# A change to a kernel

A Trainium2 kernel in raw Bass. Each change is traced through the code before it is run; then its result is given, and at the end why.

## The inputs

From the reference program:

~~~python
D_MODEL = 1024
BATCH = 1
SEQ = 512
DEPTH = 1
CHUNK = 64
MIX_WIDTH = D_MODEL
ATTN_WIDTH = MIX_WIDTH // 2
ATTN_HEAD_DIM = 64
ATTN_HEADS = ATTN_WIDTH // ATTN_HEAD_DIM
ATTN_KV_HEADS = max(1, ATTN_HEADS // 4)
ATTN_GROUP = ATTN_HEADS // ATTN_KV_HEADS
WINDOW = 128
WIN_CHUNKS = WINDOW // CHUNK
DN_WIDTH = MIX_WIDTH - ATTN_WIDTH
DN_HEAD_DIM = 128
DN_HEADS = DN_WIDTH // DN_HEAD_DIM
DN_CONV_WIDTH = 4
N_EXPERTS = 32
TOP_K = 4
D_FF = D_MODEL
SWIGLU_LIMIT = 7.0
SWIGLU_ALPHA = 1.702
MOE_BLOCK = 128
NORM_EPS = 1e-6
IN_SIZES = (ATTN_HEADS * ATTN_HEAD_DIM, ATTN_KV_HEADS * ATTN_HEAD_DIM, ATTN_KV_HEADS * ATTN_HEAD_DIM,
            DN_WIDTH, DN_WIDTH, DN_WIDTH, DN_WIDTH, DN_HEADS, DN_HEADS)
IN_WIDTH = sum(IN_SIZES)
IN_SPLITS = tuple(int(s) for s in np.cumsum(IN_SIZES)[:-1])
kernel_name = "hybrid_swa_sink_gdn_moe_block"
_drawn_inputs = setup_inputs
def setup_inputs(seed: int = 0) -> dict:
    key = jax.random.key(seed)
    ks = jax.random.split(key, 18)
    f32 = jnp.float32
    L = DEPTH
    nrm = lambda k, s: jax.random.normal(k, s, f32)
    x = nrm(ks[0], (BATCH, SEQ, D_MODEL))
    norm_mix_w = 1.0 + 0.02 * nrm(ks[1], (L, D_MODEL))
    w_in = nrm(ks[2], (L, D_MODEL, IN_WIDTH)) * D_MODEL ** -0.5
    attn_q_norm_w = 1.0 + 0.02 * nrm(ks[3], (L, ATTN_HEAD_DIM))
    attn_k_norm_w = 1.0 + 0.02 * nrm(ks[4], (L, ATTN_HEAD_DIM))
    attn_sinks = 0.5 * nrm(ks[5], (L, ATTN_HEADS))
    dn_conv_w = nrm(ks[6], (L, DN_CONV_WIDTH, 3 * DN_WIDTH)) * DN_CONV_WIDTH ** -0.5
    dn_a_log = jnp.log(jax.random.uniform(ks[7], (L, DN_HEADS), f32, 1.0, 16.0))
    dt = jnp.exp(jax.random.uniform(ks[8], (L, DN_HEADS), f32, math.log(1e-3), math.log(1e-1)))
    dn_dt_bias = dt + jnp.log(-jnp.expm1(-dt))
    dn_out_norm_w = 1.0 + 0.02 * nrm(ks[9], (L, DN_HEAD_DIM))
    w_out = nrm(ks[10], (L, MIX_WIDTH, D_MODEL)) * MIX_WIDTH ** -0.5
    norm_ffn_w = 1.0 + 0.02 * nrm(ks[11], (L, D_MODEL))
    router_w = nrm(ks[12], (L, D_MODEL, N_EXPERTS)) * D_MODEL ** -0.5
    router_b = 0.01 * nrm(ks[13], (L, N_EXPERTS))
    expert_w_gate_up = nrm(ks[14], (L, N_EXPERTS, D_MODEL, 2 * D_FF)) * D_MODEL ** -0.5
    expert_b_gate_up = 0.01 * nrm(ks[15], (L, N_EXPERTS, 2 * D_FF))
    expert_w_down = nrm(ks[16], (L, N_EXPERTS, D_FF, D_MODEL)) * D_FF ** -0.5
    expert_b_down = 0.01 * nrm(ks[17], (L, N_EXPERTS, D_MODEL))
    return {"x": x, "norm_mix_w": norm_mix_w, "w_in": w_in, "attn_q_norm_w": attn_q_norm_w,
            "attn_k_norm_w": attn_k_norm_w, "attn_sinks": attn_sinks, "dn_conv_w": dn_conv_w,
            "dn_a_log": dn_a_log, "dn_dt_bias": dn_dt_bias, "dn_out_norm_w": dn_out_norm_w,
            "w_out": w_out, "norm_ffn_w": norm_ffn_w, "router_w": router_w, "router_b": router_b,
            "expert_w_gate_up": expert_w_gate_up, "expert_b_gate_up": expert_b_gate_up,
            "expert_w_down": expert_w_down, "expert_b_down": expert_b_down}
def setup_inputs(seed=0):
    import zlib
    import numpy as np
    out = dict(_drawn_inputs(seed))
    spreads = {}
    factors = {'attn_q_norm_w': 5.147,
     'attn_k_norm_w': 6.252,
     'attn_sinks': 8.0,
     'expert_b_gate_up': 8.0,
     'expert_b_down': 8.0,
     'dn_out_norm_w': 2.697,
     'router_b': 3.101}
    for name, (base, spread) in spreads.items():
        noise = np.random.default_rng([zlib.crc32(name.encode()), seed]).standard_normal(out[name].shape)
        drawn = base * np.exp(spread * noise) if base else spread * noise
        out[name] = __import__('jax').numpy.asarray(drawn.astype(out[name].dtype))
    for name, factor in factors.items():
        out[name] = (out[name] * factor).astype(out[name].dtype)
    return out
~~~

## The kernel

This version passes the check below. Parts that the changes do not touch are left out, as marked.

~~~python
from contextlib import ExitStack
import numpy as np
import concourse.bass as bass
from concourse import mybir
from concourse.alu_op_type import AluOpType as ALU
ACT = mybir.ActivationFunctionType
AX = mybir.AxisListType
F32 = mybir.dt.float32
I32 = mybir.dt.int32
U32 = mybir.dt.uint32
P = 128
D = 1024
S = 512
NT = S // P
KD = D // P
# ... lines 16 to 19 left out
HD = 4
NE, TOPK = 32, 4
EPS = 1e-6
BT = 32
MAXB = S * TOPK // BT + NE
QW = 256
HALF = BT // 2
QH = QW // 2
KP = 6
MOST = 20
COLS = S + BT
# ... lines 31 to 39 left out
def hybrid_block(nc, x, norm_mix_w, w_in, qn_w, kn_w, sinks, conv_w, a_log, dt_bias, out_norm_w, w_out,
                 norm_ffn_w, router_w, router_b, w_gu, b_gu, w_dn, b_dn, out):
    ctx = ExitStack()
    with ctx:
# ... lines 44 to 46 left out
        def S_(name):
            if name not in sems:
                sems[name] = ctx.enter_context(nc.semaphore(name))
            return sems[name]
        WE = [sb("W0", 24576), sb("W1", 24576)]
        W0, W1 = WE
        GUW = [w[:, 0:16384].rearrange("p (k n) -> p k n", k=KD) for w in WE]
        DNW = [w[:, 16384:24576].rearrange("p (k n) -> p k n", k=KD) for w in WE]
        ident = sb("ident", P)
        XG = sb("XG", QW)
        XT = sb("XT", 2 * P)
        SIG = sb("SIG", QW)
        AT = sb("AT", 2 * P)
        GUT = sb("GU", 2 * QW)
        GU = GUT[:, :].rearrange("p (g n) -> p g n", g=2)
        BGU = sb("BGU", 2 * QW)
        RAW = sb("RAW", 2 * QH)
        RAWP = [RAW[:, QH * p:QH * p + QH] for p in range(2)]
        HTS = sb("HTS", (KD - KP) * S)[:, :].rearrange("p (k n) -> p k n", k=KD - KP)
        ACC = sb("ACC", KD * COLS)
        ACCV = ACC[:, :].rearrange("p (k n) -> p k n", k=KD)
        YTV = ACCV[:, :, S:COLS]
        LATE = sb("LATE", MAXB + 3 + 2 * NE)
        GATEB = LATE[:, 0:MAXB + 1]
        ORDER = LATE[:, MAXB + 1:MAXB + 1 + NE].bitcast(I32)
        LASTB = LATE[:, MAXB + 1 + NE:MAXB + 2 + 2 * NE].bitcast(I32)
        MARK = LATE[:, MAXB + 2 + 2 * NE:MAXB + 3 + 2 * NE]
        TOK = sb("TOK", 2 * BT, I32)
        GATE = ACCV[:, 0, S:S + NT * TOPK]
        SSH, RSH, FWT = ACCV[:, 1, S:S + 4], ACCV[:, 1, S + 4:S + 8], ACCV[:, 1, S + 8:S + 16]
        SM = ACC[:, 6 * COLS + 96:7 * COLS - BT]
# ... lines 78 to 88 left out
        NGC = small(200, 16)
        EG, EGD, EGL = small(280, 16), small(296, 16), small(312, 16)
        SSK, SCQ2, RSK, SCQ = [small(328 + 16 * i, 16) for i in range(4)]
        SB = small(216, 16)
# ... lines 93 to 98 left out
        UT = W0[:, 4096:8192].rearrange("p (k n) -> p k n", k=KD)
        SL = [W0[:, 8192 + i * KD * SLABW:8192 + (i + 1) * KD * SLABW].rearrange("p (k n) -> p k n", k=KD) for i in range(NSL)]
# ... lines 101 to 115 left out
        CAT = W1[:, 20480:24576].rearrange("p (k n) -> p k n", k=KD)
# ... lines 117 to 122 left out
        B = [dict(VA=OB[:, c, :], KA=slot(W1, 22528 + 512 * c), KAT=slot(W1, 12288 + 512 * c), LT=slot(W1, 14336 + 512 * c),
# ... lines 124 to 141 left out
        ZNW = W0[:, 23856:23984]
# ... lines 143 to 147 left out
        RW = W0[:, 23296:23552].rearrange("p (k n) -> p k n", k=KD)
# ... lines 149 to 153 left out
        RT = W0[:, 20480:22272]
        OH = RT[:, 0:512].rearrange("p (t k e) -> p t k e", t=NT, k=TOPK)
        MASK = RT[:, 512:640].rearrange("p (t e) -> p t e", t=NT)
        IO32 = RT[:, 640:672]
        IOB = RT[:, 800:800 + MAXB + 1]
        ONE32 = RT[:, 900:932]
        STRU = RT[:, 932:1060]
        ONER = RT[:, 1060:1188]
        TOKM = RT[:, 1188:1192]
        PRE = RT[:, 1428:1556].rearrange("p (t e) -> p t e", t=NT)
        BLKI, TPOS, BLK = RT[:, 1196:1212].bitcast(I32), RT[:, 1212:1228], RT[:, 1228:1244]
        RKI = RT[:, 1276:1292].bitcast(I32)
        NBF, BEF, BSF = [RT[:, 1292 + 32 * i:1324 + 32 * i] for i in range(3)]
        NBI = RT[:, 1388:1420].bitcast(I32)
        SEL = AT[:, 0:P].rearrange("p (t m) -> p t m", t=NT)
        RANK0 = RT[:, 1748:1752]
        KEY, K8, KI8 = RT[:, 672:704], RT[:, 704:712], RT[:, 712:720].bitcast(U32)
        FEW, TOTAL = RT[:, 720:721], RT[:, 721:722]
        MOVED, NBZ, AFTER = RT[:, 724:756], RT[:, 764:796], RT[:, 1752:1784]
        GSUM, GREC = RT[:, 1420:1424], RT[:, 1424:1428]
        BASE = RT[:, 1620:1748].rearrange("p (t e) -> p t e", t=NT)
        LISTS = W0[:, 22272:24080]
        OHB = LISTS[:, 0:512].rearrange("p (t k e) -> p t k e", t=NT, k=TOPK)
        B1 = LISTS[:, 0:NT * TOPK * (MAXB + 1)].rearrange("p (t k b) -> p t k b", t=NT, k=TOPK)
# ... lines 178 to 184 stand in the diff
        XTV = XT[:, :].rearrange("p (c f) -> p c f", c=NC)
        ATV = AT[:, :].rearrange("p (c f) -> p c f", c=NC)
        PS = [ctx.enter_context(nc.psum_tensor(f"PS{i}", [P, 512], F32))[:, :] for i in range(2)]
        HTP = ctx.enter_context(nc.psum_tensor("HTP", [P, KP, 512], F32))
        PS += [HTP[:, i, :] for i in range(KP)]
        PSC = HTP[:, 2:4, :]
        PA = PS[0:2]
        TA, TB, AO, XP = PS[2], PS[3], PS[6], PS[7]
        RANKS = PS[0][:, 0:NT * NE].rearrange("p (t e) -> p t e", t=NT)
        COUNT = PS[1][:, 480:480 + NE]
        XSP = PS[1][:, 0:QW]
        LISTL, TOKL, GATEL = [PS[1][0:MAXB + 1, a:b] for a, b in ((256, 320), (256, 288), (288, 320))]
        GATEP = PS[1][:, 320:320 + MAXB + 1]
        LGP = [PS[5][:, 0:NE], PS[4][:, 0:NE]]
        GPS, DPS, YG = PS[0], PS[1][:, 0:QW], PS[1][:, QW:2 * QW]
        DPE = PS[7][:, 0:QW]
        GATED, UP = GU[:, 0, :], GU[:, 1, :]
        ACTV = GATED.rearrange("p (f c) -> p c f", c=NC)
        OP = [W0[:, D * t:D * t + D] for t in range(NT)]
        OPS = [PS[i] for i in (2, 3, 4, 5)]
        def bc(v, n):
            a = v.shape[1]
            return v.rearrange("p (a o) -> p a o", o=1).to_broadcast([P, a, n])
        def bm(v, a):
# ... lines 209 to 215 left out
        def within(i, most, why):
            return i if isinstance(i, int) else nc.s_assert_within(i, 0, most, skip_runtime_bounds_check_because=why)
        def tokens_of(engine, i, first, count):
            at = within(i, MAXB, "no routing gives more than MAXB blocks, and one is gathered behind them")
            row = TOK[i:i + 1, first:first + count] if isinstance(i, int) else bass.at_runtime_partition(TOK[0:1, first:first + count], at)
            return nc.values_load_multi_w_load_instructions(row, engines=[engine], min_val=0, max_val=COLS - 1 if first < BT else S - 1,
                                                            skip_runtime_bounds_check_because="a token, or a column behind the last one")[1]
# ... lines 223 to 227 left out
        def _(sp):
            def gu_bias(e, p):
                for q in range(4):
                    sp.dma_start(RAWP[p][q:P:32, :],
                                 b_gu[e].rearrange("(g j h n) -> g h j n", g=2, j=4, h=2)[q // 2, q % 2]).then_inc(S_(f"bias_in{p}"), 16)
            def dn_bias(e, p):
                for h in range(2):
                    sp.dma_start(RAWP[p][4 + h:P:32, :].rearrange("j (c x) -> j c x", c=4),
                                 b_dn[e].rearrange("(h c j x) -> h j c x", h=2, c=4, j=4)[h]).then_inc(S_(f"bias_in{p}"), 16)
            def gu_part(e, p, parts, through=None):
                for q in parts:
                    if through is not None:
# ... lines 240 to 242 left out
            def dn_part(e, p, parts, through=None):
                for q in parts:
                    if through is not None:
# ... lines 246 to 309 left out
            gu_part(0, 0, [3])
            sp.wait_ge(S_("masks"), 2)
            for p in range(2):
                gu_bias(p, p)
                dn_bias(p, p)
            sp.wait_ge(S_("att_proj"), 2 * NT)
            dn_part(0, 0, [0])
            sp.wait_ge(S_("uw_ps"), 2 * NT)
            gu_part(0, 0, [0])
            sp.wait_ge(S_("kv_ps"), NT - 1)
            gu_part(0, 0, [1])
            sp.wait_ge(S_("vnew"), NT - 1)
            sp.wait_ge(S_("o_ps"), 1)
            gu_part(0, 0, [2])
            sp.wait_ge(S_("o_ps"), NT)
            sp.wait_ge(S_("dn_out"), NT)
            gu_part(1, 1, [3])
            dn_part(1, 1, [0])
            sp.wait_ge(S_("outproj"), 2 * NT)
            gu_part(1, 1, [0])
            dn_part(1, 1, [1])
            sp.wait_ge(S_("hn_ready"), NT)
            sp.wait_ge(S_("ht_ps"), 2 * NT)
            gu_part(1, 1, [2])
            sp.wait_ge(S_("xs_ps"), 1)
# ... lines 335 to 341 stand in the diff
                e = sp.value_load(ORDER[0:1, bass.ds(at, 1)], min_val=0, max_val=NE - 1)
                gu_part(e, p, range(4), through)
                sp.wait_ge(S_("bdn_spread"), through)
                gu_bias(e, p)
                dn_bias(e, p)
                dn_part(e, p, range(2), through)
            with sp.Fori(1, NE // 2) as r:
                reload(2 * r, 0)
                reload(2 * r + 1, 1)
            for t in range(NT):
                sp.wait_ge(S_("op_a"), t + 1)
                sp.dma_start(out[t * P:(t + 1) * P, 0:512], OP[t][:, 0:512]).then_inc(S_("out_done"), 16)
                sp.wait_ge(S_("op_v"), t + 1)
                sp.dma_start(out[t * P:(t + 1) * P, 512:D], OP[t][:, 512:D]).then_inc(S_("out_done"), 16)
            sp.wait_ge(S_("out_done"), 32 * NT)
        @block.gpsimd
        def _(g):
            g.memset(XG[:, :], 0.0).then_inc(S_("p_a"), 1)
            g.memset(ident[:, :], 0.0).then_inc(S_("p_a"), 1)
            g.memset(ONES, 1.0).then_inc(S_("masks"), 1)
            g.memset(RAW[:, :], 0.0).then_inc(S_("masks"), 1)
            g.memset(TRIU, 1.0).then_inc(S_("p_a"), 1)
            g.memset(NEGM, 0.0).then_inc(S_("p_a"), 1)
            g.wait_ge(S_("p_a"), 4)
            g.affine_select(out=ident[:, :], in_=ident[:, :], compare_op=ALU.not_equal, fill=1.0, base=0,
# ... lines 367 to 397 left out
            g.memset(SYT, 0.0).then_inc(S_("t_zero"), 1)
            g.wait_ge(S_("t_zero"), NT + 1)
            g.memset(SYT[:, 0:256:17], 1.0).then_inc(S_("t_zero"), 1)
            q_decayed(3)
            corner_masked(2)
            corner_masked(3)
            g.wait_ge(S_("dn_out"), NT)
            g.memset(PRE[:, 0, :], 0.0).then_inc(S_("consts"), 1)
            g.iota(TOKM, pattern=[[P, NT]], base=-S, channel_multiplier=1, allow_small_or_imprecise_dtypes=True).then_inc(S_("consts"), 1)
            g.iota(IO32, pattern=[[1, 32]], base=0, channel_multiplier=0, allow_small_or_imprecise_dtypes=True).then_inc(S_("consts"), 1)
            g.iota(IOB, pattern=[[1, MAXB + 1]], base=0, channel_multiplier=0, allow_small_or_imprecise_dtypes=True).then_inc(S_("consts"), 1)
            g.memset(ONE32, 1.0).then_inc(S_("consts"), 1)
            g.memset(ONER, 1.0).then_inc(S_("consts"), 1)
            g.memset(STRU, 1.0).then_inc(S_("consts"), 1)
            g.wait_ge(S_("consts"), 7)
            g.affine_select(out=STRU, in_=STRU, compare_op=ALU.is_gt, fill=0.0, base=0,
                            pattern=[[1, P]], channel_multiplier=-1).then_inc(S_("consts"), 1)
            g.wait_ge(S_("mask"), 1)
            g.tensor_copy(PRE[:, 1, :], MASK[:, 0, :]).then_inc(S_("msum"), 1)
            g.wait_ge(S_("mask"), 2)
            g.tensor_tensor(PRE[:, 2, :], MASK[:, 0, :], MASK[:, 1, :], ALU.add).then_inc(S_("msum"), 1)
            g.wait_ge(S_("mask"), 3)
            g.wait_ge(S_("msum"), 2)
            g.tensor_tensor(PRE[:, 3, :], PRE[:, 2, :], MASK[:, 2, :], ALU.add).then_inc(S_("msum"), 1)
# ... lines 422 to 432 stand in the diff
                g.wait_ge(S_("yt_ready"), i + 2)
                if not (isinstance(i, int) and i == 0):
                    g.wait_ge(S_("v_added"), i)
                    g.wait_ge(S_("g_added"), i)
                for m in range(first, BT):
                    col = ACCV[:, :, bass.ds(toks[m - first], 1)]
                    ins = g.tensor_tensor(col, col, YTV[:, :, m:m + 1], ALU.add)
                ins.then_inc(S_("g_added"), 1)
            g.wait_ge(S_("hts"), 2)
            g.wait_ge(S_("tables"), 1)
            gather(1)
            g.wait_ge(S_("tables"), 2)
            ahead = g.value_load(LASTB[0:1, NE:NE + 1], min_val=NE - 3, max_val=MAXB - 3)
            gather(2)
            gather(3)
            add_tokens(0)
            with g.Fori(1, ahead + 1) as i:
                gather(i + 3)
                add_tokens(i)
            with g.Fori(ahead + 1, ahead + 2) as i:
                add_tokens(i)
            with g.Fori(ahead + 2, ahead + 3) as i:
                add_tokens(i, MOST)
        @block.scalar
        def _(a):
# ... lines 458 to 471 left out
            a.activation(AT[:, 0:1], ONES[:, 0:1], ACT.Sqrt)
# ... lines 473 to 519 left out
            def decays(c):
                b = B[c]
                a.wait_ge(S_("dsub"), c + 1)
                for h in range(HD):
                    hs = slice(h * P, (h + 1) * P)
                    ins = a.activation(b["DEC"][:, hs], b["DEC"][:, hs], ACT.Exp, bias=NGC[:, 4 * c + h:4 * c + h + 1])
                ins.then_inc(S_("decay"), 1)
# ... lines 527 to 536 left out
            for i in range(CHU + 2):
# ... lines 538 to 569 left out
                if 10 <= i:
                    hd = i - 10
                    a.wait_ge(S_("st_ps"), 5 + hd)
                    for t in range(NT):
                        ins = a.activation(B[t]["VA"][:, hd * P:(hd + 1) * P], XP[:, t * P:(t + 1) * P], ACT.Copy, scale=SB[:, 4 * t + hd:4 * t + hd + 1])
                    ins.then_inc(S_("tm_evac"), 1)
# ... lines 576 to 595 left out
            for key, factor, count in (("KBEG", EG, NT), ("KTE", EGD, NT - 1)):
                for c in range(count):
                    for h in range(HD):
                        hs = slice(h * P, (h + 1) * P)
                        ins = a.activation(B[c][key][:, hs], B[c]["KA"][:, hs], ACT.Copy, scale=factor[:, 4 * c + h:4 * c + h + 1])
                    ins.then_inc(S_("k_scaled"), 1)
# ... lines 602 to 659 left out
            a.activation(SIG[:, 1:2], ident[:, 0:1], ACT.Exp)
            for k in range(KP, KD):
                a.wait_ge(S_("late_ps"), 1)
                a.activation(HTS[:, k - KP, :], HTP[:, k - 2, :], ACT.Copy).then_inc(S_("hts"), 1)
            a.wait_ge(S_("v_gate"), NT)
            a.activation(GATE[:, :], GATE[:, :], ACT.Exp).then_inc(S_("gexp"), 1)
            a.activation(SIG[:, 0:1], ident[:, 0:1], ACT.Sigmoid)
# ... lines 667 to 669 left out
            def gather(i):
                toks = tokens_of(a.engine, i, BT, BT)
                a.wait_ge(S_("xt_ready"), i)
                for m in range(BT):
                    ins = a.activation(XGK[:, 0:KP, m:m + 1], HTP[:, :, bass.ds(toks[m], 1)], ACT.Copy)
                if not (isinstance(i, int) and i == 1):
                    for m in range(HALF):
                        ins = a.activation(XGK[:, KP:KD, m:m + 1], HTS[:, :, bass.ds(toks[m], 1)], ACT.Copy)
                ins.then_inc(S_("a_gathered"), 1)
            def sigmoid(i):
                a.wait_ge(S_("gate_ready"), i + 1)
                if not (isinstance(i, int) and i == 0):
# ... lines 682 to 684 left out
            a.wait_ge(S_("hts"), 2)
# ... lines 686 to 688 left out
            a.activation(GATEB, GATEP, ACT.Copy).then_inc(S_("lists_done"), 1)
            a.wait_ge(S_("tables"), 2)
            nb = a.value_load(LASTB[0:1, NE - 1:NE], min_val=NE - 1, max_val=MAXB - 1) + 1
# ... lines 692 to 702 left out
        def _(pe):
# ... lines 704 to 706 left out
            def u_transposes(t):
                pe.wait_ge(S_("u_ready"), t + 1)
                for half in range(2):
# ... lines 710 to 712 left out
                    for j in range(4):
                        k = 4 * half + j
                        last = pe.transpose(PS[2 + half][:, j * P:(j + 1) * P], X[:, t, k * P:(k + 1) * P], ident[:, :])
# ... lines 716 to 724 left out
            def tok_unit(n, inside=None):
# ... lines 726 to 732 left out
                for k in range(KD):
                    last = mm(PA[n % 2][:, 0:w], UT[:, k, t * P:(t + 1) * P], SL[s % NSL][:, k, 0:w], k == 0, k == KD - 1)
                    if k == KD // 2 and inside is not None:
# ... lines 736 to 740 left out
            def conv_unit(i):
# ... lines 742 to 745 left out
                for k in range(KD):
                    last = mm(PA[n % 2], SL[s % NSL][:, k, (i % 2) * P:(i % 2) * P + P], UT[:, k, :], k == 0, k == KD - 1)
                last.then_inc(S_("proj_ps"), 1)
            def qk_transposes(t):
# ... lines 750 to 753 left out
                for h in range(4):
                    pe.transpose(TA[:, h * P:(h + 1) * P], q[:, h * P:(h + 1) * P], ident[:, :])
                pe.transpose(TB[:, 0:P], q[:, 512:640], ident[:, :]).then_inc(S_("qk_ps"), 1)
# ... lines 757 to 760 left out
            pe.transpose(XP[:, 0:48], CWR, ident[0:48, 0:48]).then_inc(S_("cw_ps"), 1)
# ... lines 762 to 778 left out
            def turn_keys(c):
# ... lines 780 to 784 left out
                for h in range(HD):
                    last = pe.transpose(PS[4 + c % 2][:, h * P:(h + 1) * P], B[c]["KA"][:, h * P:(h + 1) * P], ident[:, :])
# ... lines 787 to 813 left out
            def turned(i):
# ... lines 815 to 822 left out
                elif 2 <= i:
# ... lines 824 to 833 left out
                    for t in range(NT):
                        last = pe.transpose(XP[:, t * P:(t + 1) * P], ST[u % 2][:, t * P:(t + 1) * P], ident[:, :])
                    last.then_inc(S_("st_ps"), 1)
            for i in range(CHU + 2):
# ... lines 838 to 871 left out
                if 1 <= i <= NCH:
# ... lines 873 to 879 left out
                    for g in range(4):
                        last = pe.transpose(TA[0:k, g * P:(g + 1) * P], PB[n % 2][:, g * P:g * P + k], ident[:, :])
# ... lines 882 to 957 left out
            def dcat(c):
# ... lines 959 to 961 left out
                for h in range(HD):
                    last = pe.transpose(PS[2 + c % 2][:, h * P:(h + 1) * P], OB[:, c, h * P:(h + 1) * P], ident[:, :])
# ... lines 964 to 1015 left out
            def h_transposes(t):
                pe.wait_ge(S_("h_add"), 2 * t + 2)
                pe.wait_ge(S_("dcat"), NT)
                for half in range(2):
                    if t:
                        pe.wait_ge(S_("ht_ready"), 2 * t - 1 + half)
                    for j in range(4):
                        k = 4 * half + j
                        last = pe.transpose(PS[2 + half][:, j * P:(j + 1) * P], H[t][:, k * P:(k + 1) * P], ident[:, :])
                    last.then_inc(S_("ht_ps"), 1)
            def logits(t):
# ... lines 1027 to 1029 left out
                for k in range(KD):
                    last = mm(LGP[t % 2], ACCV[:, k, t * P:(t + 1) * P], RW[:, k, :], k == 0, k == KD - 1)
                last.then_inc(S_("lg_ps"), 1)
            for n in range(2 * NT):
# ... lines 1034 to 1042 left out
                for k in range(4, KD):
                    last = mm(PS[n % 2], CAT[:, k, t * P:(t + 1) * P], WO1[:, k - 4, half * 512:half * 512 + 512], k == 4, k == KD - 1)
# ... lines 1045 to 1054 left out
            def turned_tokens(k, tokens, to):
                for t in tokens:
                    last = pe.transpose(HTP[:, to, t * P:(t + 1) * P], HN[t][:, k:D:KD], ident[:, :])
# ... lines 1058 to 1061 left out
            for k in range(KP, KD):
# ... lines 1063 to 1065 left out
            for k in range(KP, KD):
# ... lines 1067 to 1087 left out
            pe.wait_ge(S_("hts"), 2)
# ... lines 1089 to 1091 left out
            def lists():
                pe.wait_ge(S_("t_ready"), 1)
                pe.wait_ge(S_("tg_ready"), 1)
                for t in range(NT):
                    pe.wait_ge(S_("b1_ready"), t + 1)
                    for k in range(TOPK):
                        at = (t * TOPK + k) * BT
                        last = mm(LISTL.rearrange("b (a m) -> b a m", a=2), B1[:, t, k, :], TG[:, :, at:at + BT],
# ... lines 1100 to 1102 left out
            def gate_up(i, p, rnd, first_of_expert, first):
                pe.wait_ge(S_("xt_ready"), i + 1)
                if not first:
                    pe.wait_ge(S_("gu_evac"), i)
                for k in range(KD):
                    if first_of_expert and k % 2 == 0:
                        pe.wait_ge(S_(f"gu_in{p}{k // 2}"), rnd)
                    for j in range(4):
                        rhs = GUW[p][:, k, :].rearrange("p (g n) -> p g n", g=2)[:, :, j * QW:(j + 1) * QW]
                        last = pe.matmul(GPS[32 * j:32 * j + 32, :].rearrange("p (g n) -> p g n", g=2),
                                         XT[:, 32 * k:32 * k + 32], rhs,
                                         start=(k == 0), stop=(k == KD - 1), tile_position=(0, 32 * j), skip_group_check=True)
                    if k % 2:
                        last.then_inc(S_(f"gu_read{k // 2}" if k < KD - 1 else "gu_ps"), 1)
                    if first and k in between:
                        between[k]()
            def down(i, p, rnd, to=DPS):
                pe.wait_ge(S_("at_ready"), i + 1)
                if to is DPS:
                    pe.wait_ge(S_("yt_ready"), i + 1)
                pe.wait_ge(S_(f"dn_in{p}0"), rnd)
                for k in range(KD):
                    if k == KD // 2:
                        pe.wait_ge(S_(f"dn_in{p}1"), rnd)
                    for j in range(4):
                        rhs = DNW[p][:, k, :].rearrange("p (c q x) -> p q c x", c=KD, q=4)[:, j]
                        last = pe.matmul(to[32 * j:32 * j + 32, :].rearrange("p (c x) -> p c x", c=KD),
                                         AT[:, 32 * k:32 * k + 32], rhs,
                                         start=(k == 0), stop=(k == KD - 1), tile_position=(0, 32 * j), skip_group_check=True)
                    if k == KD // 2 - 1:
                        last.then_inc(S_("dn_read"), 1)
                last.then_inc(S_("d_ps"), 1)
            def more_blocks(e, p, before, rnd, last):
                if last is None:
                    last = pe.value_load(LASTB[0:1, bass.ds(e, 1)], min_val=0, max_val=MAXB - 1)
                with pe.If(last > before + 1):
                    with pe.Fori(before + 2, last + 1) as i:
                        gate_up(i, p, rnd, False, False)
                        down(i - 1, p, rnd)
                return last
            def expert(e, p, before, rnd, prnd, last=None):
                gate_up(before + 1, p, rnd, True, False)
                down(before, 1 - p, prnd)
                return more_blocks(e, p, before, rnd, last)
            gate_up(0, 0, 16, True, True)
            pe.wait_ge(S_("rows4"), 1)
            pe.transpose(GATEP, G4, ident[0:MAXB + 1, 0:MAXB + 1]).then_inc(S_("gl_ps"), 1)
            pe.wait_ge(S_("tables"), 2)
            last = pe.value_load(LASTB[0:1, 0:1], min_val=0, max_val=MAXB - 1)
            with pe.If(last > 0):
                with pe.Fori(1, last + 1) as i:
                    gate_up(i, 0, 16, False, False)
                    down(i - 1, 0, 16)
            with pe.Fori(0, NE // 2 - 1) as r:
                last = pe.value_load(LASTB[0:1, bass.ds(2 * r, 1)], min_val=0, max_val=MAXB - 1)
                last = expert(2 * r + 1, 1, last, (r + 1) * 16, (r + 1) * 16)
                expert(2 * r + 2, 0, last, (r + 2) * 16, (r + 1) * 16)
# ... lines 1160 to 1165 stand in the diff
            pe.wait_ge(S_("v_added"), end + 1)
            pe.wait_ge(S_("g_added"), end + 1)
            for n in range(2 * NT):
                t, half = n // 2, n % 2
                if t >= 2:
                    pe.wait_ge(S_("op_v" if half else "op_a"), t - 1)
                for c in range(4):
                    ins = pe.transpose(OPS[n % 4][:, c * P:(c + 1) * P], ACCV[:, 4 * half + c, t * P:(t + 1) * P], ident[:, :])
                ins.then_inc(S_("op_ps"), 1)
        @block.vector
        def _(v):
            stt, tt, ts = v.scalar_tensor_tensor, v.tensor_tensor, v.tensor_scalar
            chain = [0]
            def link(ins):
                chain[0] += 1
                ins.then_inc(S_("v_chain"), 1)
                v.wait_ge(S_("v_chain"), chain[0])
            v.wait_ge(S_("nw_in"), 16)
            for t in range(NT):
                r = RSX[:, t:t + 1]
                v.wait_ge(S_("ssx"), t + 1)
                ts(SSX[:, t:t + 1], SSX[:, t:t + 1], 1.0 / D, EPS, ALU.mult, ALU.add).then_inc(S_("meansq"), 1)
                v.wait_ge(S_("sqrt"), t + 1)
                link(v.reciprocal(r, r))
# ... lines 1190 to 1212 left out
            for n in range(12, TOKU):
# ... lines 1214 to 1218 left out
                ins = tt(z2, z2, bm(ZNW, 2), ALU.mult)
            ins.then_inc(S_("z_done"), 1)
# ... lines 1221 to 1357 left out
            INV = SYT.rearrange("s (r j) -> s r j", r=16)
            for k in range(15):
# ... lines 1360 to 1362 left out
                ins = tt(INV[:, k + 1:16, 0:w], INV[:, k + 1:16, 0:w], part, ALU.subtract)
                if k < 14:
                    link(ins)
                else:
                    ins.then_inc(S_("sys_done"), 1)
# ... lines 1368 to 1377 left out
            for m in range(len(LEVELS) * NT):
# ... lines 1379 to 1384 left out
                elif lv == 1:
                    for at, to in ((0, 32), (64, 96)):
                        corner = h4(b["T"])[to:to + 32, :, at:at + 32]
                        ins = ts(corner, bank[to:to + 32, 0:HD * 32].rearrange("p (h n) -> p h n", h=HD), -1.0, None, ALU.mult)
                        if at:
                            ins.then_inc(S_("t_upd"), 1)
                        else:
                            link(ins)
                    v.wait_ge(S_("t_upd"), m + 1)
                    for at, to in ((0, 32), (64, 96)):
                        ins = v.transpose(h4(b["U"])[at:at + 32, :, to:to + 32], h4(b["T"])[to:to + 32, :, at:at + 32])
                    ins.then_inc(S_("u_upd"), 1)
# ... lines 1397 to 1404 left out
                v.wait_ge(S_("state"), c)
                link(tt(h4(new), h4(old), bc(EGL[:, 4 * c:4 * c + 4], P), ALU.mult))
            def state_added(c):
                new = STATES[(c + 1) % 2]
                v.wait_ge(S_("kv_ps"), c + 1)
                if c:
                    tt(new, new, PS[5], ALU.add).then_inc(S_("state"), 1)
                else:
                    v.tensor_copy(new, PS[5]).then_inc(S_("state"), 1)
            def new_values(c):
                v.wait_ge(S_("uw"), 2 * c + 1)
                v.wait_ge(S_("ws_ps"), c)
                tt(B[c]["VN"], B[c]["USOL"], PS[7], ALU.subtract).then_inc(S_("vnew"), 1)
            def out_squares(c):
                v.wait_ge(S_("sq_done"), NT + c + 1)
                v.tensor_reduce(SSO[:, 4 * c:4 * c + 4], h4(B[c]["VN"]), AX.X, ALU.add).then_inc(S_("ssq"), 1)
                v.wait_ge(S_("ssq"), NT + c + 1)
                link(tt(SSO[:, 4 * c:4 * c + 4], SSO[:, 4 * c:4 * c + 4], SCQ2[:, 4 * c:4 * c + 4], ALU.mult))
                ts(SSO[:, 4 * c:4 * c + 4], SSO[:, 4 * c:4 * c + 4], 1.0 / P, EPS, ALU.mult, ALU.add).then_inc(S_("meansq"), 1)
            def out_normed(c):
                v.wait_ge(S_("sqrt"), NT + 3 + c)
                link(v.reciprocal(RSO[:, 4 * c:4 * c + 4], RSO[:, 4 * c:4 * c + 4]))
                if c == 0:
                    v.wait_ge(S_("q_root"), 1)
# ... lines 1429 to 1434 stand in the diff
            state_added(1)
            state_scaled(2)
            new_values(2)
            state_added(2)
            out_squares(0)
            new_values(3)
            out_normed(0)
            out_squares(1)
            att_add(6)
            out_normed(1)
            out_squares(2)
            att_add(7)
            out_normed(2)
            out_squares(3)
# ... lines 1449 to 1454 stand in the diff
                v.wait_ge(S_("logits"), t + 1)
                link(v.max(MX8[:, t, :], LG[:, t, :]))
                link(v.max_index(MI8[:, t, :], MX8[:, t, :], LG[:, t, :]))
                link(v.tensor_copy(MIF[:, t, :], MI8[:, t, :]))
                ts(GATE[:, 4 * t:4 * t + 4], MX8[:, t, 0:4], MX8[:, t, 0:1], None, ALU.subtract).then_inc(S_("v_gate"), 1)
                v.wait_ge(S_("consts"), 8)
                link(tt(OH[:, t], bm(IO32, TOPK), bc(MIF[:, t, 0:TOPK], NE), ALU.is_equal))
                v.tensor_reduce(MASK[:, t, :], OH[:, t].rearrange("p k e -> p e k"), AX.X, ALU.add).then_inc(S_("mask"), 1)
            def normed(t):
                stt(out=HN[t], in0=H[t], scalar=RSH[:, t:t + 1], in1=FW, op0=ALU.mult, op1=ALU.mult).then_inc(S_("hn_ready"), 1)
            for t in range(NT):
                for half in range(2):
                    v.wait_ge(S_("outproj"), 2 * t + half + 1)
                    hh = H[t][:, half * 512:half * 512 + 512]
                    tt(hh, hh, PS[half], ALU.add).then_inc(S_("h_add"), 1)
                    if half == 0 and t >= 2:
                        top4(t - 2)
                v.wait_ge(S_("h_add"), 2 * t + 2)
                v.wait_ge(S_("ssh"), t + 1)
                ts(SSH[:, t:t + 1], SSH[:, t:t + 1], 1.0 / D, EPS, ALU.mult, ALU.add).then_inc(S_("meansq"), 1)
                v.wait_ge(S_("sqrt"), 2 * NT + 3 + t)
                link(v.reciprocal(RSH[:, t:t + 1], RSH[:, t:t + 1]))
                normed(t)
            top4(2)
# ... lines 1479 to 1484 left out
            link(ts(NBI, COUNT, float(BT - 1), None, ALU.add))
# ... lines 1486 to 1488 left out
            link(tt(SEL, bm(IO32, NT), bc(RANK0, BT), ALU.is_equal))
            tt(SEL, SEL, MASK[:, :, 0:1].to_broadcast([P, NT, BT]), ALU.mult).then_inc(S_("sel_ready"), 1)
# ... lines 1491 to 1501 left out
            link(stt(out=BASE, in0=bm(BSF, NT), scalar=float(BT), in1=RANKS, op0=ALU.mult, op1=ALU.add))
# ... lines 1503 to 1505 left out
            v.transpose(XTV, XGV).then_inc(S_("xt_ready"), 1)
            with nc.allow_low_precision(reason="one term of each sum is not zero, a whole number below 4096"):
# ... lines 1508 to 1510 left out
            link(stt(out=TPOS, in0=BLK, scalar=-float(BT), in1=RKI, op0=ALU.mult, op1=ALU.add))
            def each(v16):
                return v16.rearrange("p (t k m) -> p t k m", t=NT, m=1).to_broadcast([P, NT, TOPK, BT])
            tt(EQ, IO32.rearrange("p (t k m) -> p t k m", t=1, k=1).to_broadcast([P, NT, TOPK, BT]), each(TPOS), ALU.is_equal).then_inc(S_("eq_ready"), 1)
            v.wait_ge(S_("eq_ready"), 1)
            tt(TGV[1], EQ, each(GATE), ALU.mult).then_inc(S_("tg_ready"), 1)
            for t in range(NT):
                tt(B1[:, t], bm(IOB, TOPK), bc(BLK[:, 4 * t:4 * t + 4], MAXB + 1), ALU.is_equal).then_inc(S_("b1_ready"), 1)
            link(ts(AFTER, IO32, -2.0, FEW, ALU.add, ALU.is_ge))
            link(tt(ORDER[:, 0:NE - 1], IO32[:, 0:NE - 1], AFTER[:, 0:NE - 1], ALU.add))
            link(ts(ORDER[:, NE - 1:NE], FEW, 2.0, None, ALU.add))
            link(tt(AFTER[:, 0:NE - 1], AFTER[:, 0:NE - 1], NBZ[:, 1:NE], ALU.mult))
            link(stt(out=LASTB[:, 0:NE - 1], in0=BEF[:, 0:NE - 1], scalar=-1.0, in1=AFTER[:, 0:NE - 1], op0=ALU.add, op1=ALU.add))
            link(tt(TOTAL, BEF[:, NE - 1:NE], K8[:, 0:1], ALU.subtract))
            link(ts(LASTB[:, NE - 1:NE], TOTAL, -1.0, None, ALU.add))
            link(ts(LASTB[:, NE:NE + 1], TOTAL, -3.0, None, ALU.add))
            v.wait_ge(S_("list_ps"), 1)
            ts(TOK[0:MAXB + 1, BT:2 * BT], TOKL, float(S), float(S - 1), ALU.add, ALU.min).then_inc(S_("tables"), 1)
            link(stt(out=TOKP, in0=TOKL, scalar=0.0, in1=IO32[0:MAXB + 1, :], op0=ALU.is_equal, op1=ALU.mult))
            stt(out=TOK[0:MAXB + 1, 0:BT], in0=TOKL, scalar=float(S), in1=TOKP, op0=ALU.add, op1=ALU.add).then_inc(S_("tables"), 1)
            v.tensor_copy(G4.rearrange("b (j m) -> b j m", j=4), bm(GATEL, 4)).then_inc(S_("rows4"), 1)
            v.wait_ge(S_("tables"), 2)
            def gate_of(i):
                at = within(i, MAXB, "no routing gives more than MAXB blocks")
                return GATEB[:, bass.ds(at, 1)]
            def x_turn(i):
# ... lines 1537 to 1543 stand in the diff
                tt(GU, GPS.rearrange("p (g n) -> p g n", g=2), BGU[:, :].rearrange("p (g n) -> p g n", g=2), ALU.add).then_inc(S_("gu_evac"), 1)
                v.wait_ge(S_("gu_evac"), i + 1)
                ts(GATED, GATED, LIMIT, None, ALU.min).then_inc(S_("gate_ready"), 1)
                x_turn(i + 1)
                ts(UP, UP, LIMIT, -LIMIT, ALU.min, ALU.max)
                v.wait_ge(S_("sig_ready"), i + 1)
                if first:
                    v.wait_ge(S_("lists_done"), 1)
                stt(out=SIG[:, :], in0=SIG[:, :], scalar=gate_of(i), in1=GATED, op0=ALU.mult, op1=ALU.mult).then_inc(S_("glu"), 1)
# ... lines 1553 to 1572 stand in the diff
                    ins = v.stream_shuffle(SIG[:, QH * h:QH * h + QH], RAWP[p], [4 + h] * 32)
                ins.then_inc(S_("bdn_spread"), 1)
                v.wait_ge(S_("bdn_spread"), i + 1)
            def y_evac(i, toks, start=DPS):
                v.wait_ge(S_("d_ps"), i + 2)
                stt(out=YG, in0=SIG[:, :], scalar=gate_of(i), in1=start, op0=ALU.mult, op1=ALU.add).then_inc(S_("y_ready"), 1)
                v.wait_ge(S_("y_ready"), i + 1)
                if not (isinstance(i, int) and i == 0):
                    v.wait_ge(S_("g_added"), i)
                    v.wait_ge(S_("v_added"), i)
                v.transpose(YTV, YG.rearrange("p (k m) -> p k m", k=KD)).then_inc(S_("yt_ready"), 1)
                v.wait_ge(S_("yt_ready"), i + 2)
                for m in range(len(toks)):
# ... lines 1586 to 1593 stand in the diff
                activate(1, 0, False, 0)
            with v.If(last > 1):
# ... lines 1596 to 1608 stand in the diff
                last = expert(2 * r + 1, 1, last, (r + 1) * 16)
                expert(2 * r + 2, 0, last, (r + 2) * 16)
            last = v.value_load(LASTB[0:1, NE - 2:NE - 1], min_val=0, max_val=MAXB - 1)
            end = v.value_load(LASTB[0:1, NE - 1:NE], min_val=0, max_val=MAXB - 1)
            end_toks = tokens_of(v.engine, end, 0, MOST)
            expert(NE - 1, 1, last, NE * 8, end)
            spread_dn_bias(end, 1)
            y_evac(end, end_toks, DPE)
            for t in range(NT):
                v.wait_ge(S_("op_ps"), 2 * t + 2)
                v.tensor_copy(OP[t][:, 512:D], OPS[2 * t % 4 + 1]).then_inc(S_("op_v"), 1)
_INS = ["x", "norm_mix_w", "w_in", "attn_q_norm_w", "attn_k_norm_w", "attn_sinks", "dn_conv_w", "dn_a_log", "dn_dt_bias",
        "dn_out_norm_w", "w_out", "norm_ffn_w", "router_w", "router_b", "expert_w_gate_up", "expert_b_gate_up",
        "expert_w_down", "expert_b_down"]
def kernel(**inputs):
    import numpy as _np
    import concourse.bacc as _bacc
    from concourse import mybir as _mybir
    from concourse.bass_utils import run_bass_kernel_spmd as _run
    nc = _bacc.Bacc("TRN2", target_bir_lowering=False, num_devices=1, dynamic_dma_scratch_size=256)
    arrays, args = {}, []
    for name in _INS:
        a = _np.ascontiguousarray(inputs[name])[0]
        arrays[f"in_{name}"] = a
        args.append(nc.dram_tensor(f"in_{name}", a.shape, _mybir.dt.from_np(a.dtype), kind="ExternalInput").ap())
# ... lines 1634 to 1637 left out
~~~

## The check

Each version is built for the chip and then run in the instruction-level simulator with its race detector on. The run must end, and the outputs must be finite and agree with the reference within bounds. A version can fail by a data race, a semaphore race, a deadlock, NaN or inf, wrong values, a read of memory that it has not written, or a refusal by the build. The simulator fills memory that was never written with NaN and refuses most reads of bytes that still belong to an earlier tile.

## Change 1, to the kernel above

~~~diff
--- before.py
+++ after.py
@@ -178,7 +178,7 @@
         EQ = GUT[:, :].rearrange("p (t k m) -> p t k m", t=NT, k=TOPK)
         TG = W0[:, 20480:24576].rearrange("p (a n) -> p a n", n=NT * TOPK * BT)[:, 0:8:7, :]
         TGV = [TG[:, i, :].rearrange("p (t k m) -> p t k m", t=NT, k=TOPK) for i in range(2)]
-        G4 = LISTS[0:MAXB + 1, 1552:1680]
+        G4 = AT[0:MAXB + 1, 0:P]
         TOKP = KEY[0:MAXB + 1, :]
         XGV = XG[:, :].rearrange("p (f c) -> p c f", c=NC)
         XGK = XG[:, :].rearrange("p (k m) -> p k m", k=KD)
@@ -335,7 +335,7 @@
             sp.wait_ge(S_("d_ps"), 1)
             gu_part(1, 1, [1])
             sp.wait_ge(S_("tables"), 2)
-            sp.wait_ge(S_("lists_done"), 1)
+            sp.wait_ge(S_("rows4"), 1)
             dn_part(0, 0, [1])
             def reload(at, p):
                 through = sp.value_load(LASTB[0:1, bass.ds(at - 2, 1)], min_val=0, max_val=MAXB - 1) + 1
@@ -422,11 +422,10 @@
             g.wait_ge(S_("eq_ready"), 1)
             g.tensor_tensor(TGV[0], EQ, TOKM.rearrange("p (t k m) -> p t k m", k=1, m=1).to_broadcast([P, NT, TOPK, BT]), ALU.mult).then_inc(S_("t_ready"), 1)
             def gather(i):
-                first = 0 if isinstance(i, int) and i == 1 else HALF
-                toks = tokens_of(g.engine, i, BT + first, BT - first)
+                toks = tokens_of(g.engine, i, BT + HALF, HALF)
                 g.wait_ge(S_("xt_ready"), i)
-                for m in range(first, BT):
-                    ins = g.tensor_copy(XGK[:, KP:KD, m:m + 1], HTS[:, :, bass.ds(toks[m - first], 1)])
+                for m in range(HALF):
+                    ins = g.tensor_copy(XGK[:, KP:KD, HALF + m:HALF + m + 1], HTS[:, :, bass.ds(toks[m], 1)])
                 ins.then_inc(S_("g_gathered"), 1)
             def add_tokens(i, first=HALF):
                 toks = tokens_of(g.engine, i, first, BT - first)
@@ -1160,6 +1159,8 @@
             last = pe.value_load(LASTB[0:1, NE - 2:NE - 1], min_val=0, max_val=MAXB - 1)
             end = pe.value_load(LASTB[0:1, NE - 1:NE], min_val=0, max_val=MAXB - 1)
             expert(NE - 1, 1, last, NE * 8, NE * 8, end)
+            for _ in range(6):
+                pe.transpose(PS[6][:, 0:P], ident[:, :], ident[:, :])
             down(end, 1, NE * 8, DPE)
             for _ in range(26):
                 pe.transpose(PS[6][:, 0:P], ident[:, :], ident[:, :])
@@ -1429,6 +1430,13 @@
                 link(tt(RSO[:, 4 * c:4 * c + 4], RSO[:, 4 * c:4 * c + 4], SCQ[:, 4 * c:4 * c + 4], ALU.mult))
                 link(tt(h4(OB[:, c, :]), h4(OB[:, c, :]), bc(RSO[:, 4 * c:4 * c + 4], P), ALU.mult))
                 tt(OB[:, c, :], OB[:, c, :], DZ[:, c, 0:512], ALU.mult).then_inc(S_("dn_out"), 1)
+            def spread_gu_bias(e, p, rnd):
+                v.wait_ge(S_(f"bias_in{p}"), rnd * 6)
+                v.sem_inc(S_("passed"), 1)
+                for q in range(4):
+                    ins = v.stream_shuffle(BGU[:, QH * q:QH * q + QH], RAWP[p], [q] * 32)
+                ins.then_inc(S_("bias_spread"), 1)
+                v.wait_ge(S_("bias_spread"), e + 1)
             state_added(0)
             state_scaled(1)
             new_values(1)
@@ -1449,6 +1457,7 @@
             out_normed(3)
             v.wait_ge(S_("res_in"), 16 * (NT + 4))
             tt(RW, RW, bc(FWT, NE), ALU.mult).then_inc(S_("rw_scaled"), 1)
+            spread_gu_bias(0, 0, 16)
             def top4(t):
                 v.wait_ge(S_("lg_ps"), t + 1)
                 stt(out=LG[:, t, :], in0=LGP[t % 2], scalar=RSH[:, t:t + 1], in1=RB, op0=ALU.mult, op1=ALU.add).then_inc(S_("logits"), 1)
@@ -1537,7 +1546,7 @@
                 v.wait_ge(S_("a_gathered"), i)
                 v.wait_ge(S_("g_gathered"), i)
                 v.tensor_copy(XT[:, :], XG[:, :]).then_inc(S_("xt_ready"), 1)
-            def activate(i, p, first, before_p=None):
+            def activate(i, p, first, before_p=None, turn_first=False):
                 v.wait_ge(S_("gu_ps"), i + 1)
                 if not first:
                     v.wait_ge(S_("at_ready"), i)
@@ -1553,20 +1562,17 @@
                 v.wait_ge(S_("glu"), i + 1)
                 stt(out=GATED, in0=UP, scalar=1.0, in1=SIG[:, :], op0=ALU.add, op1=ALU.mult).then_inc(S_("act_ready"), 1)
                 v.wait_ge(S_("act_ready"), i + 1)
-                if not first:
+                def prepare():
                     spread_dn_bias(i - 1, before_p)
-                    toks = tokens_of(v.engine, i - 1, 0, HALF)
+                    return tokens_of(v.engine, i - 1, 0, HALF)
+                if not first and not turn_first:
+                    toks = prepare()
                 v.wait_ge(S_("d_ps"), i + 1)
                 v.transpose(ATV, ACTV).then_inc(S_("at_ready"), 1)
+                if turn_first:
+                    toks = prepare()
                 if not first:
                     y_evac(i - 1, toks)
-            def spread_gu_bias(e, p, rnd):
-                v.wait_ge(S_(f"bias_in{p}"), rnd * 6)
-                v.sem_inc(S_("passed"), 1)
-                for q in range(4):
-                    ins = v.stream_shuffle(BGU[:, QH * q:QH * q + QH], RAWP[p], [q] * 32)
-                ins.then_inc(S_("bias_spread"), 1)
-                v.wait_ge(S_("bias_spread"), e + 1)
             def spread_dn_bias(i, p):
                 v.sem_inc(S_("passed"), 1)
                 for h in range(2):
@@ -1586,8 +1592,13 @@
                     col = ACCV[:, :, bass.ds(toks[m], 1)]
                     ins = tt(col, col, YTV[:, :, m:m + 1], ALU.add)
                 ins.then_inc(S_("v_added"), 1)
+            toks = tokens_of(v.engine, 1, BT, HALF)
+            v.wait_ge(S_("hts"), 2)
+            v.wait_ge(S_("xt_ready"), 1)
+            for m in range(HALF):
+                ins = v.tensor_copy(XGK[:, KP:KD, m:m + 1], HTS[:, :, bass.ds(toks[m], 1)])
+            link(ins)
             v.memset(MARK, 0.0).then_inc(S_("yt_ready"), 1)
-            spread_gu_bias(0, 0, 16)
             activate(0, 0, True)
             last = v.value_load(LASTB[0:1, 0:1], min_val=0, max_val=MAXB - 1)
             with v.If(last > 0):
@@ -1596,13 +1607,14 @@
                 with v.Fori(2, last + 1) as i:
                     activate(i, 0, False, 0)
             def expert(e, p, before, rnd, last=None):
+                turn_first = last is not None
                 spread_gu_bias(e, p, rnd)
-                activate(before + 1, p, False, 1 - p)
+                activate(before + 1, p, False, 1 - p, turn_first)
                 if last is None:
                     last = v.value_load(LASTB[0:1, bass.ds(e, 1)], min_val=0, max_val=MAXB - 1)
                 with v.If(last > before + 1):
                     with v.Fori(before + 2, last + 1) as i:
-                        activate(i, p, False, p)
+                        activate(i, p, False, p, turn_first)
                 return last
             with v.Fori(0, NE // 2 - 1) as r:
                 last = v.value_load(LASTB[0:1, bass.ds(2 * r, 1)], min_val=0, max_val=MAXB - 1)
~~~

### Trace

1. The diff, hunk by hunk.
- G4 moves from LISTS (in W0) to `AT[0:MAXB + 1, 0:P]`.
- sp waits for `rows4` in place of `lists_done` before `dn_part(0, 0, [1])`.
- The gpsimd `gather` always takes columns HALF..BT of XGK, k = 6, 7.
- PE gains six transposes into PS[6][:, 0:P] before `down(end, 1, NE * 8, DPE)`.
- `spread_gu_bias` is defined earlier and its first call moves in front of top4 (BGU, RAWP[0], `bias_in0`, `passed`, `bias_spread`).
- `activate` gains `turn_first`, which puts the AT transpose before the down-bias spread.
- Vector copies 16 columns of HTS into XGK for block 1.
- `expert` sets `turn_first` for the last expert.

2. G4 in AT. MAXB = 2048/32 + 32 = 96, so G4 is 97 partitions by 128 columns and AT has 256. SEL is also AT[:, 0:P]. Can G4 overwrite SEL while PE still reads it? Vector passes `v.wait_ge(S_("list_ps"), 1)` first. The list matmuls follow the selection matmuls on PE, and the Trainium skill's TensorE page says matmuls start and complete in program order. Closed. Can the first AT transpose overwrite G4 before PE reads it? `activate(0)` waits for `lists_done`, which follows ACT's copy of GATEP, itself the result of that read. Closed by `if first: v.wait_ge(S_("lists_done"), 1)`.

3. Weight load into W0. DNW[0] starts at 16384, so its second half is 20480..24576: RT, LISTS and TG. Readers there: PE's reads of B1 and TG end at `list_ps`; the ORDER and LASTB arithmetic is linked; TOKP's read ends with `tables` = 2. The G4 copy reads PSUM and writes AT. PE's transpose reads only AT and ident, so nothing of it needs `lists_done`. `rows4` is incremented once, and both sp and pe wait for it. Closed.

4. Gather of block 1. ACT writes k = 0..5 for m = 0..31, vector k = 6, 7 for m = 0..15, and gpsimd k = 6, 7 for m = 16..31. Together they cover 256 columns with no overlap. Vector's tokens are TOK[1, 32:48], written before `v.wait_ge(S_("tables"), 2)`. HTS is ordered by `hts` >= 2 and the earlier XG read by `xt_ready` >= 1. `link(ins)` closes the copies before `x_turn(1)`. ACT's block 2 writes wait for `xt_ready` >= 2, which `x_turn(1)` gives after reading XG. No cycle: vector has passed `list_ps`, and PE waited for `hts` 2 before its lists. Sound.

5. Early gate/up bias. `rnd * 6` = 96 for rnd = 16: four `gu_bias` and two `dn_bias` DMAs of 16 each. sp issues them after `masks` 2 and before its waits for `att_proj` and `outproj`, so vector does not wait for its own later work. `bias_spread` reaches 1 as before. BGU has its own allocation; its printed reader is `activate`. Whether a left-out line borrows BGU as scratch is not printed.

6. `turn_first`. In `activate(end)`, vector waits for `d_ps` >= end + 1, transposes to AT (`at_ready` = end + 1), spreads the bias of block end - 1 into SIG, then runs `y_evac(end - 1)`. GATED's last SIG read is closed by `act_ready`. PE may now run `down(end)` into PS[7] while vector works on PS[1]; those are different banks. An ordinary `down(i)` still waits for `yt_ready` >= i + 1. `toks` is set on either branch before use. Closed.

7. Six transposes into PS[6]. `PS += [HTP[:, i, :] ...]` makes PS[6] = HTP[:, 4, :] and PS[7] = HTP[:, 5, :]. ACT's gather reads `HTP[:, :, bass.ds(toks[m], 1)]`, all six banks, bank 4 among them. Is the last ACT gather finished?
Vector's `x_turn(i)` waits for `a_gathered` >= i and raises `xt_ready` to i + 1. `activate(end)` calls `x_turn(end + 1)`, so ACT must run gather(end + 1), which may start at `xt_ready` >= end + 1.

8. Concrete counts with end = 70. The last `gate_up(70)` waits for `xt_ready` >= 71 and `gu_evac` >= 70. The value 71 comes from `x_turn(70)` in `activate(69)` and proves gather 70 done; it also releases gather 71. `down(69)` waits for `at_ready` >= 70 and `yt_ready` >= 70, both given by `activate(69)`. Then come the six transposes, with no wait of their own. Only `down(70)` waits for `at_ready` >= 71, which vector gives after `x_turn(71)` has waited for `a_gathered` >= 71. The 26 old transposes stand behind that wait; the new six stand before it.

9. Does ACT's order close it? If gather 71 preceded sigmoid(69), `sig_ready` 70 would lead through `at_ready` 70 to PE. The ACT loop is left out. The printed `nb` = end + 1 and the pattern of gather(1) before the first sigmoid suit a loop of gather(i + 1), sigmoid(i) for i = 1..end, which leaves gather 71 after sigmoid(69). No printed wait then orders it with PE.

10. Bytes. Row end + 1 holds no tokens, so TOKL is 0 and `min(0 + 512, 511)` gives column 511. PE writes columns 0..127 of bank 4. No value is harmed by an overlap of bytes, and all real gathers are complete. The bank is the same on all four quadrants, though. The Trainium skill's PSUM page says a TensorE write and a ScalarE read of one bank and quadrant collide even at disjoint columns, and asks for ordering by bank. The middle trips are unaffected, since the transposes run once.

11. Weighing. The G4 move, the split gather, the bias move and the earlier AT turn are covered by the waits quoted. The remaining fault is PE writing HTP bank 4 with no order against ACT's gather(end + 1). It is likely to be reported as a PSUM bank conflict. Two doubts remain: the ACT loop is left out, and the columns are disjoint, so a check by bytes or by actual overlap in time could let it through. The forecast is a data race.

Verdict before the run: it fails with a data race (chance of passing: 42 in 100).

### Result

The version failed with a data race.

~~~text
PsumBankConflict: PSUM bank conflict (core 0): PE WRITE(HTP) and the earlier Activation READ(HTP) both use PSUM bank 6, partitions 0-31, and nothing orders them: the earlier instruction is Activation instruction #4195 and engine PE is only synchronized with Activation instructions through #4163.
Prior Instruction I-2639 : ACT Activation out=[dt.float32@XG_set+31:[[256, 128], [32, 6]]] in=[dt.float32@HTP_set:R[Activation_tmp_2637][[3072, 128], [512, 6]], 0, 1, 0] func=ActivationFunctionType.Copy 
Current Instruction I-4640 :  PE Matmult out=[dt.float32@HTP_set+2048:[[3072, 128], [1, 128]]] in=[dt.float32@ident_set:[[128, 128], [1, 128]], dt.float32@ident_set:[[128, 128], [1, 128]]] start_tensor_calc=True stop_tensor_calc=True is_transpose=True tile_size=(128, 128) tile_position=(0, 0) 
~~~

## Trying a fix

Steps 7 to 10 found this fault: HTP_set+2048 is PS[6], PSUM bank 6, and XG_set+31 fits m = 31 in the last ACT gather. Activation #4195 lies 32 past #4163. PE must await `a_gathered` end + 1; every spare bank-6 choice within HTP would collide too.

~~~diff
--- before.py
+++ after.py
@@ -1160,4 +1160,5 @@
             end = pe.value_load(LASTB[0:1, NE - 1:NE], min_val=0, max_val=MAXB - 1)
             expert(NE - 1, 1, last, NE * 8, NE * 8, end)
+            pe.wait_ge(S_("a_gathered"), end + 1)
             for _ in range(6):
                 pe.transpose(PS[6][:, 0:P], ident[:, :], ident[:, :])
~~~

The increment rides on the last ACT copy of gather(end + 1), and vector already waits for that count before `at_ready` end + 1, so the count is reached. That gather needs `xt_ready` end + 1, which exists before `gate_up(end)`, and any sigmoid ahead of it needs only earlier PE work, so no cycle arises. Vector's earlier AT turn and `down(end)` into PS[7] might still hide a fault, though the printed waits cover them. Chance of passing: 90 in 100.

The patched version passed the check.

The run confirms that `pe.wait_ge(S_("a_gathered"), end + 1)` is reached and orders the transposes behind the read; the patched version was not run on a chip. It cures the fault and gives up the overlap of the six transposes with that gather. The gather reads all of `HTP`, banks 2 to 7, so the transposes would collide with it in any other bank of `HTP` too. This wait is not the only cure, though standing behind `at_ready` would undo the hunk. That gather(end + 1) runs follows from the printed `x_turn(end + 1)`, which waits for its count. Its place among the sigmoids, on which the try's argument against a cycle leans, rests on the left-out ACT loop.

## Why change 1 failed

The deciding rule is in the message and in the Trainium skill's PSUM page: two engines on one bank and quadrant need an order, even at disjoint columns. By that page a chip that overlaps them raises `PSUM_COLLISION`, status 1004, although the gathered block goes unused. Before the change, the only filler transposes here were the 26 behind `down(end)`, and its `at_ready` wait protected them.

The trace in hindsight. Step 8 decided it: with end = 70, `xt_ready` 71, `at_ready` 70 and `yt_ready` 70 leave gather 71 unproved before the transposes. Steps 7 and 10 supplied the shared bank and the quadrant rule. Step 9 rested on the left-out ACT loop; the message's counts fit its order, though the message does not name the block. Step 11's doubt about disjoint columns is settled, since the checker orders by bank. Steps 2 and 5 also leaned on left-out lines, the readers of SEL and possible scratch use of BGU. The other hunks stand in the patched version, so the check raised nothing against them together; none was run alone.

To carry over. When PE writes to PSUM are added or moved in front of a wait, list every read or write by another engine in the same bank and quadrant, also those through a wider tensor name, and check that a wait still orders each of them with the PE writes.
